# A change to a kernel

A Trainium2 kernel in Tile for eight cores. Each change is traced through the code before it is run; then its result is given, and at the end why.

## The reference

~~~python
import math
import jax, jax.numpy as jnp
from jax import lax
import numpy as np
D_MODEL = 1024
BATCH = 1
SEQ = 1024
DEPTH = 1
D_MIX = D_MODEL
D_SSM = D_MIX // 2
SSM_GROUP = 16
N_SSM_GROUPS = D_SSM // SSM_GROUP
SSM_STATE = 64
N_DIR = 2
D_FOURIER = D_MIX - D_SSM
N_FOURIER_HEADS = 4
FOURIER_HEAD_DIM = D_FOURIER // N_FOURIER_HEADS
D_FF = 2816
CONV_WIDTH = 3
RMS_EPS = 1e-6
DT_MIN = 1e-3
DT_MAX = 1e-1
kernel_name = "hymba_style_s5_fnet_convffn_encoder"
def rmsnorm(x, g):
    xf = x.astype(jnp.float32)
    y = xf * lax.rsqrt(jnp.mean(xf * xf, axis=-1, keepdims=True) + RMS_EPS)
    return (y * g.astype(jnp.float32)).astype(x.dtype)
def _ssm_combine(left, right):
    a_l, b_l = left
    a_r, b_r = right
    return a_r * a_l, a_r * b_l + b_r
def s5_direction(uf, lam_re, lam_im, log_dt, b_re, b_im, c_re, c_im, reverse):
    f32 = jnp.float32
    lam = lax.complex(lam_re.astype(f32), lam_im.astype(f32))
    dt = jnp.exp(log_dt.astype(f32))[:, None]
    lam_bar = jnp.exp(lam * dt)
    b = lax.complex(b_re.astype(f32), b_im.astype(f32))
    b_bar = ((lam_bar - 1.0) / lam)[..., None] * b
    c = lax.complex(c_re.astype(f32), c_im.astype(f32))
    bu = jnp.einsum('gph,blgh->blgp', b_bar, uf)
    a = jnp.broadcast_to(lam_bar, (1, uf.shape[1]) + lam_bar.shape)
    _, states = lax.associative_scan(_ssm_combine, (a, bu), reverse=reverse, axis=1)
    return jnp.einsum('ghp,blgp->blgh', c, states).real
def s5_mixer(u, lam_re, lam_im, log_dt, b_re, b_im, c_re, c_im, d_skip, w_glu, b_glu):
    bsz, L, _ = u.shape
    uf = u.astype(jnp.float32)
    ug = uf.reshape(bsz, L, N_SSM_GROUPS, SSM_GROUP)
    y = (s5_direction(ug, lam_re[0], lam_im[0], log_dt[0], b_re[0], b_im[0], c_re[0], c_im[0], False)
         + s5_direction(ug, lam_re[1], lam_im[1], log_dt[1], b_re[1], b_im[1], c_re[1], c_im[1], True))
    y = (y.reshape(bsz, L, D_SSM) + d_skip.astype(jnp.float32) * uf).astype(u.dtype)
    z = jax.nn.gelu(y)
    return z * jax.nn.sigmoid(z @ w_glu + b_glu)
def fourier_mixer(v, w_fourier):
    bsz, L, _ = v.shape
    vh = v.astype(jnp.float32).reshape(bsz, L, N_FOURIER_HEADS, FOURIER_HEAD_DIM)
    mixed = jnp.fft.fft2(vh, axes=(1, 3), norm='ortho').real.astype(v.dtype)
    out = jnp.einsum('blhc,hcd->blhd', mixed, w_fourier)
    return out.reshape(bsz, L, D_FOURIER)
def conv_ffn(h, w_up, conv_w, conv_b, w_down):
    L = h.shape[1]
    up = h @ w_up
    half = CONV_WIDTH // 2
    padded = jnp.pad(up, ((0, 0), (half, half), (0, 0)))
    conv = conv_b
    for k in range(CONV_WIDTH):
        conv = conv + conv_w[k] * padded[:, k:k + L]
    gate, val = jnp.split(conv, 2, axis=-1)
    return (jax.nn.gelu(gate) * val) @ w_down
def setup_float32(seed: int = 0) -> dict:
    key = jax.random.key(0)
    ks = jax.random.split(key, 24)
    f32 = jnp.float32
    G, P, H = N_SSM_GROUPS, SSM_STATE, SSM_GROUP
    def nrm(k, shape, scale):
        return jax.random.normal(k, shape, f32) * scale
    x = jax.random.normal(ks[0], (BATCH, SEQ, D_MODEL), f32)
    g_mix = 1.0 + nrm(ks[1], (DEPTH, D_MODEL), 0.02)
    w_in = nrm(ks[2], (DEPTH, D_MODEL, D_MIX), D_MODEL ** -0.5)
    ssm_lam_re = -0.5 * jnp.exp(nrm(ks[3], (DEPTH, N_DIR, G, P), 0.05))
    n_idx = jnp.arange(P, dtype=f32)
    ssm_lam_im = math.pi * n_idx + nrm(ks[4], (DEPTH, N_DIR, G, P), 0.01)
    ssm_log_dt = jax.random.uniform(ks[5], (DEPTH, N_DIR, G), f32,
                                    math.log(DT_MIN), math.log(DT_MAX))
    b_scale = (2.0 * H) ** -0.5
    ssm_b_re = nrm(ks[6], (DEPTH, N_DIR, G, P, H), b_scale)
    ssm_b_im = nrm(ks[7], (DEPTH, N_DIR, G, P, H), b_scale)
    c_scale = P ** -0.5
    ssm_c_re = nrm(ks[8], (DEPTH, N_DIR, G, H, P), c_scale)
    ssm_c_im = nrm(ks[9], (DEPTH, N_DIR, G, H, P), c_scale)
    ssm_d = nrm(ks[10], (DEPTH, D_SSM), 1.0)
    w_glu = nrm(ks[11], (DEPTH, D_SSM, D_SSM), D_SSM ** -0.5)
    b_glu = nrm(ks[12], (DEPTH, D_SSM), 0.02)
    w_fourier = nrm(ks[13], (DEPTH, N_FOURIER_HEADS, FOURIER_HEAD_DIM, FOURIER_HEAD_DIM),
                    FOURIER_HEAD_DIM ** -0.5)
    w_out = nrm(ks[14], (DEPTH, D_MIX, D_MODEL), D_MIX ** -0.5)
    g_ffn = 1.0 + nrm(ks[15], (DEPTH, D_MODEL), 0.02)
    w_up = nrm(ks[16], (DEPTH, D_MODEL, 2 * D_FF), D_MODEL ** -0.5)
    conv_w = nrm(ks[17], (DEPTH, CONV_WIDTH, 2 * D_FF), CONV_WIDTH ** -0.5)
    conv_b = nrm(ks[18], (DEPTH, 2 * D_FF), 0.02)
    w_down = nrm(ks[19], (DEPTH, D_FF, D_MODEL), D_FF ** -0.5)
    g_final = 1.0 + nrm(ks[20], (D_MODEL,), 0.02)
    return {
        "x": x, "g_mix": g_mix, "w_in": w_in,
        "ssm_lam_re": ssm_lam_re, "ssm_lam_im": ssm_lam_im, "ssm_log_dt": ssm_log_dt,
        "ssm_b_re": ssm_b_re, "ssm_b_im": ssm_b_im, "ssm_c_re": ssm_c_re, "ssm_c_im": ssm_c_im,
        "ssm_d": ssm_d, "w_glu": w_glu, "b_glu": b_glu, "w_fourier": w_fourier,
        "w_out": w_out, "g_ffn": g_ffn, "w_up": w_up, "conv_w": conv_w, "conv_b": conv_b,
        "w_down": w_down, "g_final": g_final,
    }
def reference_float32(x, g_mix, w_in, ssm_lam_re, ssm_lam_im, ssm_log_dt, ssm_b_re, ssm_b_im,
              ssm_c_re, ssm_c_im, ssm_d, w_glu, b_glu, w_fourier, w_out, g_ffn, w_up,
              conv_w, conv_b, w_down, g_final):
    h = x
    for i in range(DEPTH):
        xn = rmsnorm(h, g_mix[i])
        proj = xn @ w_in[i]
        u = proj[..., :D_SSM]
        v = proj[..., D_SSM:]
        y_ssm = s5_mixer(u, ssm_lam_re[i], ssm_lam_im[i], ssm_log_dt[i], ssm_b_re[i],
                         ssm_b_im[i], ssm_c_re[i], ssm_c_im[i], ssm_d[i], w_glu[i], b_glu[i])
        y_fft = fourier_mixer(v, w_fourier[i])
        h = h + jnp.concatenate([y_ssm, y_fft], axis=-1) @ w_out[i]
        h = h + conv_ffn(rmsnorm(h, g_ffn[i]), w_up[i], conv_w[i], conv_b[i], w_down[i])
    return rmsnorm(h, g_final)
_drawn_inputs = setup_float32
def setup_float32(seed=0):
    import zlib
    import numpy as np
    out = dict(_drawn_inputs(seed))
    spreads = {}
    factors = {'g_mix': 4.707,
     'ssm_lam_re': 8.0,
     'b_glu': 8.0,
     'g_ffn': 4.033,
     'conv_b': 4.046,
     'g_final': 2.95}
    for name, (base, spread) in spreads.items():
        noise = np.random.default_rng([zlib.crc32(name.encode()), seed]).standard_normal(out[name].shape)
        drawn = base * np.exp(spread * noise) if base else spread * noise
        out[name] = __import__('jax').numpy.asarray(drawn.astype(out[name].dtype))
    for name, factor in factors.items():
        out[name] = (out[name] * factor).astype(out[name].dtype)
    return out
def setup_inputs():
    return {k: jnp.asarray(v).astype(jnp.bfloat16) for k, v in setup_float32(0).items()}
def reference(**inputs):
    out = reference_float32(**{k: v.astype(jnp.float32) for k, v in inputs.items()})
    return jax.tree.map(lambda v: v.astype(jnp.bfloat16), out)
~~~

## The kernel

This version passes the check below. Parts that the changes do not touch are left out, as marked.

~~~python
import math
import ml_dtypes
import numpy as np
import concourse.bass as bass
from concourse import mybir
from concourse.libnrt import get_dma_mask_from_physical
from concourse.replica_groups import PhysicalAddress, logical_to_physical_core_id
AF = mybir.ActivationFunctionType
ALU = mybir.AluOpType
BF = mybir.dt.bfloat16
F32 = mybir.dt.float32
ALL = ("core_a", "core_b", "hbm")
GROUPS = [list(range(8))]
TWO_PI = 2.0 * math.pi
NFF = 11
NPRE = 4
NOWN = 3
EPS = 1e-6
MAGIC = 12582912.0
TURN = 2.0 * math.pi * (1 - 1e-6)
C_ID, C_CC, C_SC, C_IOTA, C_ALT = 0, 128, 256, 384, 512
C_END = 514
def input_shard_spec():
    return {
        "ssm_lam_re": (None, None, ALL, None),
        "ssm_lam_im": (None, None, ALL, None),
        "ssm_log_dt": (None, None, ALL),
        "ssm_b_re": (None, None, ALL, None, None),
        "ssm_b_im": (None, None, ALL, None, None),
        "ssm_c_re": (None, None, ALL, None, None),
        "ssm_c_im": (None, None, ALL, None, None),
        "ssm_d": (None, ALL),
        "w_fourier": (None, ("core_a", "core_b"), None, "hbm"),
    }
def _constants():
    c = np.zeros((128, C_END), np.float64)
    p = np.arange(128)
    c[:, C_ID : C_ID + 128] = np.eye(128)
    ang = 2 * np.pi * ((p[:, None] * p[None, :]) % 128) / 128
    c[:, C_CC : C_CC + 128] = np.cos(ang) / np.sqrt(128)
    c[:, C_SC : C_SC + 128] = np.sin(ang) / np.sqrt(128)
    c[:, C_IOTA : C_IOTA + 128] = p[None, :]
    c[:, C_ALT] = 1 / 32
    c[:, C_ALT + 1] = -1 / 32
    tok = 8 * p[:, None] + np.arange(8)[None, :]
    k = np.arange(512)
    ang = 2 * np.pi * ((tok[:, :, None] * k[None, None, :]) % 1024) / 1024
    cs = np.concatenate([np.cos(ang), np.sin(ang)], 2) / 32
    edge = np.zeros((2, 8, 130))
    edge[0, 1:, 0] = 1
    edge[1, :7, 129] = 1
    b = ml_dtypes.bfloat16
    return [np.ascontiguousarray(v).astype(b) for v in (c, cs, edge)]
def _route(arm, rank):
    base = arm.logical - arm.logical % 8
    dst = logical_to_physical_core_id(base + rank)
    return PhysicalAddress.from_phys(dst), get_dma_mask_from_physical(arm.pa.phys, dst)
def kernel(tc, ins, outs):
    nc = tc.nc
    V, S, G, T = nc.vector, nc.scalar, nc.gpsimd, nc.tensor
    out = outs[0]
    c_np, cs_np, ed_np = _constants()
    cst_d = nc.inline_tensor(c_np, "cst")
    cs_d = nc.inline_tensor(cs_np, "cstab")
    ed_d = nc.inline_tensor(ed_np, "edge")
    pid = nc.sync.partition_id()
    x_d = ins["x"]
    with tc.sbuf_pool(name="wp", bufs=1) as wp, tc.psum_pool(name="ps", bufs=8) as pp:
        def ps(shape, dt=F32):
            return pp.tile(shape, dt, tag="b", name="b")
        sp = wp
        def sb(shape, dt, name, pool=None):
            return (pool or sp).tile(shape, dt, name=name, tag=name)
        wup = [sb([128, 2, 1408], BF, f"wup{k}", wp) for k in range(8)]
        wout = sb([128, 8, 1024], BF, "wout", wp)
        wglu = sb([128, 4, 512], BF, "wglu", wp)
        cst = sb([128, C_END], BF, "cst_sb", wp)
        gfin = sb([128, 1024], BF, "gfin", wp)
        vec = sb([128, 96], F32, "vec", wp)
        bgh = sb([128, 4], F32, "bgh", wp)
        xown = sb([128, 1024], BF, "xown", wp)
        xh = sb([128, 1024], BF, "xh", wp)
        hsel = sb([128, 130], BF, "hsel", wp)
        zz = sb([64, 8, 130], BF, "zz", wp)
# ... lines 85 to 91 left out
        hT = sb([128, 8, 130], BF, "hT", wp)
        hg = sb([128, 8, 130], BF, "hg", wp)
        hn = sb([128, 8, 130], BF, "hn", wp)
        hp = sb([128, 8, 130], BF, "hp", wp)
        sq = sb([128, 8, 130], BF, "sq", wp)
        mhalf = sb([128, 8], F32, "mhalf", wp)
        dum = sb([128, 2], F32, "dum", wp)
        ident = cst[:, C_ID : C_ID + 128]
        with tc.sbuf_pool(name="fp", bufs=1) as fp:
            sp = fp
            xr = sb([128, 8, 1024], BF, "xr")
            xT = sb([128, 8, 8, 128], BF, "xT")
            ET = mybir.EngineType
            man = tc.manual_schedule(engines={ET.PE, ET.DVE, ET.Activation, ET.Pool, ET.SP})
            man.__enter__()
            pst = sb([128, 128], BF, "pst")
            ld4 = sb([128, 2], BF, "ld4")
            V.memset(pst[:], 0.0)
            V.memset(dum[:], 0.0)
            S.dma_start(out=ld4[64:68, :], in_=ins["ssm_log_dt"][0].rearrange("d g -> g d"))
            S.dma_start(
                out=pst[0:4, :].rearrange("g (d p) -> g d p", d=2),
                in_=ins["ssm_lam_re"][0].rearrange("d g p -> g d p"),
            )
            S.dma_start(
                out=pst[32:36, :].rearrange("g (d p) -> g d p", d=2),
                in_=ins["ssm_lam_im"][0].rearrange("d g p -> g d p"),
            )
            S.activation(dum[:, 0:1], dum[:, 1:2], AF.Exp)
            nc.sync.dma_start(out=cst[:], in_=cst_d[:, :])
            win = sb([128, 8, 192], BF, "win")
            w_in = ins["w_in"][0].rearrange("(k p) c -> p k c", p=128)
            wf = sb([128, 64], BF, "wf")
            gmx = sb([128, 8], BF, "gmx")
            G.dma_start(out=wf[:], in_=ins["w_fourier"][0, 0])
            nc.sync.dma_start(out=win[:, :, 64:192], in_=w_in[:, :, bass.ds((pid // 2) * 128 + 512, 128)])
            G.dma_start(out=gmx[:], in_=ins["g_mix"][0].rearrange("(k p) -> p k", p=128))
            bst = sb([128, 2, 4, 16], BF, "bst")
            for ri, nm in enumerate(("ssm_b_re", "ssm_b_im")):
                for d in range(2):
                    G.dma_start(
                        out=bst[64 * d : 64 * d + 64, ri],
                        in_=ins[nm][0, d].rearrange("g p h -> p g h"),
                    )
            cstg = sb([64, 2, 2, 64], BF, "cstg")
            for ri, nm in enumerate(("ssm_c_re", "ssm_c_im")):
                S.dma_start(
                    out=cstg[:, ri], in_=ins[nm][0].rearrange("d g h p -> (g h) d p")
                )
            xv = x_d[0].rearrange("(c j) d -> c j d", j=8)
            for j in range(8):
                nc.sync.dma_start(out=xr[:, j, :], in_=xv[:, j, :])
                if j == 1:
                    nc.sync.dma_start(out=win[:, :, 0:64], in_=w_in[:, :, bass.ds(pid * 64, 64)])
            dcol = sb([128, 4], BF, "dcol")
            dc1 = sb([16, 4], BF, "dc1")
            G.dma_start(out=dc1[:], in_=ins["ssm_d"][0].rearrange("(g h) -> h g", h=16))
            cs = sb([128, 8, 1024], BF, "cs")
            for h in range(2):
                nc.sync.dma_start(out=cs[:, 4 * h : 4 * h + 4], in_=cs_d[:, 4 * h : 4 * h + 4, :])
            nc.sync.dma_start(out=wglu[:], in_=ins["w_glu"][0].rearrange("(p k) c -> p k c", k=4))
            wo = ins["w_out"][0].rearrange("(h p k) c -> h p k c", h=2, k=4)
            for h in range(4):
                nc.sync.dma_start(
                    out=wout[:, 2 * h : 2 * h + 2], in_=wo[h // 2, :, 2 * (h % 2) : 2 * (h % 2) + 2]
                )
            vB = sb([128, 128], BF, "vB")
            half = pid % 2
            cw_rows = ins["conv_w"][0].rearrange("k c -> (k c)")
            cw_rows = cw_rows.rearrange("(q s t p) -> s q t p", s=2, t=11, p=128)
            cb_rows = ins["conv_b"][0].rearrange("(q s t p) -> s q t p", s=2, t=11, p=128)
            bgl = sb([128, 4], BF, "bgl")
            nc.sync.dma_start(out=bgl[:], in_=ins["b_glu"][0].rearrange("(p m) -> p m", m=4))
            nc.sync.dma_start(out=xown[:], in_=x_d[0, bass.ds(pid * 128, 128), :])
            V.memset(xh[:], 0.0)
            V.memset(hsel[:], 0.0)
            nc.sync.dma_start(out=xh[0:1, :], in_=x_d[0, bass.ds((pid * 128 + 1023) % 1024, 1), :])
            nc.sync.dma_start(out=xh[1:2, :], in_=x_d[0, bass.ds((pid * 128 + 128) % 1024, 1), :])
            nc.sync.dma_start(out=hsel[0:2, :].unsqueeze(1), in_=ed_d[:, bass.ds(pid, 1), :])
            for q in range(6):
                nc.sync.dma_start(
                    out=vB[11 * q : 11 * q + 11, :], in_=cw_rows[bass.ds(half, 1), q].rearrange("s t p -> (s t) p")
                )
            for q in range(2):
                nc.sync.dma_start(
                    out=vB[66 + 11 * q : 77 + 11 * q, :],
                    in_=cb_rows[bass.ds(half, 1), q].rearrange("s t p -> (s t) p"),
                )
            nc.sync.dma_start(out=vB[88:96, :], in_=ins["g_ffn"][0].rearrange("(t p) -> t p", p=128))
            nc.sync.dma_start(out=gfin[:], in_=ins["g_final"].rearrange("(o d) -> o d", o=1).to_broadcast([128, 1024]))
            wu = ins["w_up"][0].rearrange("(k p) (b s c) -> s k p b c", p=128, b=2, s=2)
            wd = ins["w_down"][0].rearrange("(s t p) c -> s t p c", s=2, p=128)
            def load_up(k):
                for b in range(2):
                    nc.sync.dma_start(
                        out=wup[k][:, b, :], in_=wu[bass.ds(half, 1), k, :, b, :].rearrange("s p c -> (s p) c")
                    )
            for k in range(NPRE):
                load_up(k)
            V.memset(ones[:], 1.0)
            V.memset(zz[:, 0, 0:1], 0.0)
            V.memset(zz[:, 7, 129:130], 0.0)
            V.memset(yf[:, 0, 0:1], 0.0)
            V.memset(yf[:, 7, 129:130], 0.0)
            V.memset(mhalf[:], -0.5)
            X = sb([128, 2, 4, 128], BF, "X")
            V.memset(X[0:64, :, :, 0:1], 0.0)
            V.memset(X[64:128, :, :, 127:128], 0.0)
            bpad = sb([128, 2, 4, 240], BF, "bpad")
            CW = sb([128, 2, 4, 17, 16], BF, "CW")
# ... lines 202 to 204 left out
            NQ = 9
# ... lines 206 to 211 left out
            tps, pjs = {}, {}
            def x_transpose(j):
                tps[j] = ps([128, 8, 128], BF)
                for k in range(8):
                    T.transpose(tps[j][:, k, :], xr[:, j, 128 * k : 128 * k + 128], ident)
            def x_square(j):
                S.activation(junk, xr[:, j, :], AF.Square, accum_out=ss[:, j : j + 1])
            def x_evict(j):
                V.tensor_copy(xT[:, j], tps[j][:])
            def rstd(h):
                s_ = slice(4 * h, 4 * h + 4)
                G.tensor_scalar(rinv[:, s_], ss[:, s_], 1.0 / 1024, EPS, ALU.mult, ALU.add)
                G.tensor_tensor(rinv[:, s_], rinv[:, s_], mhalf[:, 0:4], ALU.pow)
            def project(jp):
                pjs[jp] = ps([128, 2, 192])
                for jj in range(2):
                    for k in range(8):
                        T.matmul(
                            pjs[jp][:, jj, :], xT[:, 2 * jp + jj, k, :], Wc[:, k, :], start=k == 0, stop=k == 7
                        )
            def evict_u(jp):
                V.tensor_mul(
                    utok[:, :, 2 * jp : 2 * jp + 2, :].rearrange("c g j h -> c j g h"),
                    pjs[jp][:, :, 0:64].rearrange("c j (g h) -> c j g h", h=16),
                    rinv[:, 2 * jp : 2 * jp + 2].unsqueeze(2).unsqueeze(3).to_broadcast([128, 2, 4, 16]),
                )
            def evict_v(jp):
                for jj in range(2):
                    j = 2 * jp + jj
                    S.activation(pq[:, j, :], pjs[jp][:, jj, 64:192], AF.Identity, scale=rinv[:, j : j + 1])
# ... lines 242 to 288 left out
            AB = sb([128, 128], BF, "AB")
# ... lines 290 to 335 left out
            BSH = [128, 2, 4, 16]
# ... lines 337 to 348 left out
            BL = sb([128, 2, 4, 128], BF, "BL")
            m1 = sb([128, 2, 4, 144], BF, "m1")
            m2 = sb([128, 2, 4, 144], BF, "m2")
            SH = [128, 4, 8, 16]
            def bc_b(ri):
                return bb[:, ri].unsqueeze(2).to_broadcast(SH)
            def bc_p(ri):
                return pwb[:, ri].rearrange("p j g -> p g j").unsqueeze(3).to_broadcast(SH)
            def v4(m):
                return m[:, :, 0:128].rearrange("p g (j h) -> p g j h", h=16)
            G.tensor_mul(v4(m2[:, 0]), bc_b(1), bc_p(1))
# ... lines 360 to 388 left out
            BT = sb([128, 2, 4, 128], BF, "BT")
# ... lines 390 to 395 left out
            cc = sb([128, 2, 4, 16], F32, "cc")
# ... lines 397 to 405 left out
            U = sb([128, 4, 128], BF, "U")
            CO = sb([128, 2, 4, 8, 16], BF, "CO")
            SQ = [128, 4, NQ, 16]
            def bc_c(ri):
                return cc[:, ri].unsqueeze(2).to_broadcast(SQ)
            def bc_q(ri):
                return pw[:, ri].rearrange("p q g -> p g q").unsqueeze(3).to_broadcast(SQ)
            def v9(m):
                return m.rearrange("p g (j h) -> p g j h", h=16)
            G.tensor_mul(v9(m2[:, 0]), bc_c(1), bc_q(1))
# ... lines 416 to 420 left out
            E = sb([128, 2, 4, 128], BF, "E")
# ... lines 422 to 457 left out
            KM = sb([128, 4, 128], BF, "KM")
# ... lines 459 to 463 left out
            Z = sb([128, 2, 4, 128], BF, "Z")
            def scan(ri):
                V.tensor_tensor_scan(
                    Z[:, ri].rearrange("p g c -> p (g c)"),
                    rdec[:].rearrange("p g c -> p (g c)"),
                    zin[:, ri].rearrange("p g c -> p (g c)"),
                    0.0,
                    ALU.mult,
                    ALU.add,
                )
# ... lines 474 to 497 left out
            for j in range(8):
                T.matmul(op_[:], pq[:, j, 64:128], cs[:, j, 512:1024], start=j == 0, stop=j == 7)
            es = hT[0:64].rearrange("p a b -> p (a b)")[:, 0:513]
            os_ = hg[0:64].rearrange("p a b -> p (a b)")[:, 0:513]
            S.copy(es[:, 0:512], ep[:])
# ... lines 503 to 516 left out
            for g in range(4):
                T.matmul(y_ps[:, g, :], U[:, g, :], KM[:, g, :], start=True, stop=False)
                for ri in range(2):
                    T.matmul(
                        y_ps[:, g, :],
                        X[:, ri, g, :],
                        CO[:, ri, g].rearrange("p j h -> p (j h)"),
                        start=False,
                        stop=ri == 1,
                    )
            Zt = hn[:].rearrange("p a b -> p (a b)")[:, 0:512].rearrange("p (j g h) -> p j g h", j=8, g=4)
            S.activation(
                Zt.rearrange("c j g h -> c g j h"),
# ... lines 530 to 533 left out
            for j in (0, 7, 1, 2, 3, 4, 5, 6):
                T.matmul(
                    z_ps[j // 4][:, j % 4, :], Zt[:, j].rearrange("c g h -> c (g h)"), hid[:], start=True, stop=True
                )
            zo = zz[:, :, 1:129].rearrange("p r (c j) -> p r c j", j=8)
            S.copy(zz[:, 1:8, 0:1], z_ps[1][:, 3, 15:127:16].unsqueeze(2))
            S.copy(zz[:, 0:7, 129:130], z_ps[0][:, 0, 16:128:16].unsqueeze(2))
            V.tensor_copy(zo[:, :, :, 0:4], z_ps[0][:].rearrange("p j (r c) -> p r c j", c=16))
            S.copy(zo[:, :, :, 4:8], z_ps[1][:].rearrange("p j (r c) -> p r c j", c=16))
            man.__exit__(None, None, None)
            vps = ps([128, 96], BF)
            T.transpose(vps[:], vB[0:96, :], cst[0:96, C_ID : C_ID + 96])
            V.tensor_copy(vec[:], vps[:])
            S.mul(bgh[:], bgl[:], 0.5)
            with tc.collective(replica_groups=GROUPS, shared_outs=[fP[:], zP[:]], sems=2) as cc:
                for n, (dst, src) in enumerate(((fP, yf), (zP, zz))):
                    inc = cc.remote_dma_broadcast_einops(
                        dst[:], src[:], remote_sem=cc.sems[n], rearrange="R (P Q) S F -> S (R P) Q F",
                        sizes={"Q": 4},
                    )
                    cc.wait_inc(cc.sems[n], inc.ins.remote_sem_inc() if hasattr(inc, "ins") else inc, acquire=[dst[:]])
            for k in range(NPRE, 8):
                G.memset(wup[k][0:1, :, 0:1], 0.0)
                load_up(k)
        with tc.sbuf_pool(name="lp", bufs=1, reuse_waits="tile") as lp:
            wdn = []
            def load_dn(t):
                G.memset(wdn[t][0:1, 0:1], 0.0)
                nc.sync.dma_start(out=wdn[t][:], in_=wd[bass.ds(half, 1), t].rearrange("s p c -> (s p) c"))
            for t in range(NFF):
                wdn.append(sb([128, 1024], BF, f"wdn{t}", lp))
            for t in range(5):
                load_dn(t)
            gath = sb([128, 8, 1024], BF, "gath", lp)
            hb = [ps([128, 3, 130]) for _ in range(3)]
            def hps(m):
                return hb[m // 3][:, m % 3, :]
            for m in range(8):
                T.matmul(
                    hps(m), xh[:, 128 * m : 128 * m + 128], hsel[:], start=m % 3 == 0, stop=False,
                    skip_group_check=True,
                )
                T.matmul(
                    hps(m)[:, 1:129], xown[:, 128 * m : 128 * m + 128], ident, start=False, stop=False,
                    skip_group_check=True,
                )
            for k in range(4):
                for m in range(8):
                    T.matmul(
                        hps(m), wout[:, 4 + k, 128 * m : 128 * m + 128], fP[:, k, :], start=False, stop=False,
                        skip_group_check=True,
                    )
            for m in range(4):
                g_ps = ps([128, 130])
                for k in range(4):
                    T.matmul(g_ps[:], wglu[:, k, m:512:4], zP[:, k, :], start=k == 0, stop=k == 3)
                S.activation(gt[:, m, :], g_ps[:], AF.Tanh, bias=bgh[:, m : m + 1], scale=1.0)
                V.scalar_tensor_tensor(zg[:, m], gt[:, m], 1.0, zP[:, m], ALU.add, ALU.mult)
            for m in range(8):
                for k in range(4):
                    T.matmul(
                        hps(m), wout[:, k, 128 * m : 128 * m + 128], zg[:, k, :], start=False, stop=k == 3,
                        skip_group_check=True,
                    )
                S.activation(sq[:, m, :], hps(m), AF.Square)
                V.tensor_scalar_mul(hg[:, m, :], hps(m), vec[:, 88 + m : 89 + m])
            s_ps = ps([128, 2])
            rh = sb([128, 2], F32, "rh", wp)
            V.memset(rh[:], 1.0)
            for m in range(8):
                T.matmul(s_ps[:, 0:1], sq[:, m, 0:128], ones[:, 0:1], start=m == 0, stop=m == 7)
                T.matmul(
                    s_ps[0:2, 1:2], sq[:, m, 128:130], ones[:, 0:1], start=False, stop=m == 7, skip_group_check=True
                )
            V.tensor_scalar(rh[:, 0:1], s_ps[:, 0:1], 1.0 / 1024, EPS, ALU.mult, ALU.add)
            V.tensor_scalar(rh[0:2, 1:2], s_ps[0:2, 1:2], 1.0 / 1024, EPS, ALU.mult, ALU.add)
            G.tensor_tensor(rh[:], rh[:], mhalf[:, 0:2], ALU.pow)
            dgh = sb([128, 130], BF, "dgh", wp)
            V.tensor_scalar_mul(dgh[:, 0:128], ident, rh[:, 0:1])
            V.tensor_scalar_mul(dgh[0:2, 128:130], cst[0:2, C_ID : C_ID + 2], rh[0:2, 1:2])
            rb_ps = ps([128, 130])
            T.matmul(rb_ps[:, 0:128], ones[:], dgh[:, 0:128], start=True, stop=True)
            T.matmul(rb_ps[:, 128:130], ones[0:2, :], dgh[0:2, 128:130], start=True, stop=True)
            rbs = sb([128, 130], BF, "rbs", wp)
            V.tensor_copy(rbs[:], rb_ps[:])
            for q in range(4):
                V.tensor_mul(
                    hn[:, 2 * q : 2 * q + 2, :], hg[:, 2 * q : 2 * q + 2, :],
                    rbs[:].unsqueeze(1).to_broadcast([128, 2, 130]),
                )
            for m in range(8):
                S.copy(hT[:, m, :], hps(m))
            def to_peer(cc, dst, src):
                for arm in tc.SwitchCoreId([mybir.EngineType.Pool], n=128):
                    pa, mask = _route(arm, (arm.logical % 8) ^ 1)
                    cc.remote_dma(
                        dst, src, remote_sem=cc.sems[0], pid=pa.pnc, routing_id=pa.rid, dma_engine_mask=mask
                    )
                cc.wait_inc(cc.sems[0], 16, acquire=[dst])
            with tc.collective(
                replica_groups=GROUPS, shared_outs=[hp[:]], sems=1, alternate_barrier_sems=True
            ) as cc:
                to_peer(cc, hp[:], hn[:])
            op = lp
            o_ps = [ps([128, 512]) for _ in range(4)]
            for t in range(5, NFF):
                load_dn(t)
            ps_out = sb([128, 1024], BF, "ps_out", lp)
            ps_in = sb([128, 1024], BF, "ps_in", lp)
            def ffn(i, src, acc, first, last):
                u_p = ps([128, 2, 130])
                for b in range(2):
                    for k in range(8):
                        T.matmul(
                            u_p[:, b, :], wup[k][:, b, 128 * i : 128 * i + 128], src[:, k, :],
                            start=k == 0, stop=k == 7,
                        )
                cv = op.tile([128, 2, 128], F32, tag="cv", name="cv", bufs=3)
                ga = op.tile([128, 128], F32, tag="ga", name="ga", bufs=3)
                hh = op.tile([128, 128], BF, tag="hh", name="hh", bufs=3)
                for b in range(2):
                    t = i + 11 * b
                    S.activation(
                        cv[:, b, :], u_p[:, b, 1:129], AF.Identity,
                        bias=vec[:, 66 + t : 67 + t], scale=vec[:, 22 + t : 23 + t],
                    )
                    V.scalar_tensor_tensor(
                        cv[:, b, :], u_p[:, b, 0:128], vec[:, t : t + 1], cv[:, b, :], ALU.mult, ALU.add
                    )
                    V.scalar_tensor_tensor(
                        cv[:, b, :], u_p[:, b, 2:130], vec[:, 44 + t : 45 + t], cv[:, b, :], ALU.mult, ALU.add
                    )
                S.activation(ga[:], cv[:, 0, :], AF.Gelu_apprx_tanh)
                V.tensor_mul(hh[:], ga[:], cv[:, 1, :])
                for h in range(2):
                    T.matmul(
                        acc[h][:], hh[:], wdn[i][:, 512 * h : 512 * h + 512], start=first, stop=last,
                        skip_group_check=True,
                    )
            for i in range(NOWN):
                ffn(i, hn, o_ps[0:2], i == 0, False)
            for i in range(NFF):
                ffn(i, hp, o_ps[2:4], i == 0, i == NFF - 1)
            S.copy(ps_out[:, 0:512], o_ps[2][:])
            V.tensor_copy(ps_out[:, 512:1024], o_ps[3][:])
            with tc.collective(
                replica_groups=GROUPS, shared_outs=[ps_in[:]], sems=1, alternate_barrier_sems=True
            ) as cc:
                to_peer(cc, ps_in[:], ps_out[:])
            for i in range(NOWN, NFF):
                if i == NOWN:
                    for h in range(2):
                        for m in range(4):
                            T.matmul(
                                o_ps[h][:, 128 * m : 128 * m + 128], hT[:, 4 * h + m, 1:129], ident,
                                start=False, stop=False, skip_group_check=True,
                            )
                if i == NFF - 1:
                    for h in range(2):
                        T.matmul(
                            o_ps[h][:], ident, ps_in[:, 512 * h : 512 * h + 512], start=False, stop=False,
                            skip_group_check=True,
                        )
                ffn(i, hn, o_ps[0:2], False, i == NFF - 1)
            fs = op.tile([128, 2], F32, name="fs")
            jf = op.tile([128, 1024], BF, name="jf")
            og = op.tile([128, 1024], F32, name="og")
            for h in range(2):
                c = slice(512 * h, 512 * h + 512)
                S.activation(jf[:, c], o_ps[h][:], AF.Square, scale=1.0 / 32, accum_out=fs[:, h : h + 1])
                V.tensor_mul(og[:, c], o_ps[h][:], gfin[:, c])
            fr = op.tile([128, 1], F32, name="fr")
            V.scalar_tensor_tensor(fr[:], fs[:, 0:1], EPS, fs[:, 1:2], ALU.add, ALU.add)
            G.tensor_tensor(fr[:], fr[:], mhalf[:, 0:1], ALU.pow)
            of = op.tile([128, 1024], BF, name="of")
            V.tensor_scalar_mul(of[:, 0:640], og[:, 0:640], fr[:])
            S.mul(of[:, 640:1024], og[:, 640:1024], fr[:])
            with tc.collective(
                replica_groups=GROUPS, shared_outs=[gath[:]], sems=7, alternate_barrier_sems=True
            ) as cc:
                for arm in tc.SwitchCoreId([ET.Pool, ET.SP], n=128):
                    r = arm.logical % 8
                    if r:
                        pa, mask = _route(arm, 0)
                        cc.remote_dma(
                            gath[:, r, :], of[:], remote_sem=cc.sems[r - 1], pid=pa.pnc, routing_id=pa.rid,
                            dma_engine_mask=mask,
                        )
                    else:
                        cc.wait_entry_barrier(synchronizes=[gath[:]])
                        nc.sync.dma_start(out=out[0, 0:128, :], in_=of[:])
                        for q in (2, 1, 3, 4, 6, 5, 7):
                            src = logical_to_physical_core_id(arm.logical + q)
                            n = bin(get_dma_mask_from_physical(src, arm.pa.phys)).count("1")
                            cc.wait_inc(cc.sems[q - 1], n, acquire=[gath[:, q, :]])
                            nc.sync.dma_start(out=out[0, 128 * q : 128 * q + 128, :], in_=gath[:, q, :])
~~~

## The check

Each version is built for the chip and then run in the instruction-level simulator with its race detector on. The run must end, and the outputs must be finite and agree with the reference within bounds. A version can fail by a data race, a semaphore race, a deadlock, NaN or inf, wrong values, a read of memory that it has not written, or a refusal by the build. The simulator fills memory that was never written with NaN and refuses most reads of bytes that still belong to an earlier tile. Tile gives a tile its slot at its first write; tiles of one tag take their slots in the order in which the code first writes them, while other ready work may be reordered; a deadlock over slots is found when the kernel is built.

## Change 1, to the kernel above

~~~diff
--- before.py
+++ after.py
@@ -13,8 +13,9 @@
 GROUPS = [list(range(8))]
 TWO_PI = 2.0 * math.pi
 NFF = 11
-NPRE = 4
-NOWN = 3
+NPRE = 5
+NOWN = 4
+NDN = 4
 EPS = 1e-6
 MAGIC = 12582912.0
 TURN = 2.0 * math.pi * (1 - 1e-6)
@@ -147,37 +148,41 @@
             dc1 = sb([16, 4], BF, "dc1")
             G.dma_start(out=dc1[:], in_=ins["ssm_d"][0].rearrange("(g h) -> h g", h=16))
             cs = sb([128, 8, 1024], BF, "cs")
-            for h in range(2):
-                nc.sync.dma_start(out=cs[:, 4 * h : 4 * h + 4], in_=cs_d[:, 4 * h : 4 * h + 4, :])
-            nc.sync.dma_start(out=wglu[:], in_=ins["w_glu"][0].rearrange("(p k) c -> p k c", k=4))
-            wo = ins["w_out"][0].rearrange("(h p k) c -> h p k c", h=2, k=4)
-            for h in range(4):
-                nc.sync.dma_start(
-                    out=wout[:, 2 * h : 2 * h + 2], in_=wo[h // 2, :, 2 * (h % 2) : 2 * (h % 2) + 2]
-                )
             vB = sb([128, 128], BF, "vB")
             half = pid % 2
             cw_rows = ins["conv_w"][0].rearrange("k c -> (k c)")
             cw_rows = cw_rows.rearrange("(q s t p) -> s q t p", s=2, t=11, p=128)
             cb_rows = ins["conv_b"][0].rearrange("(q s t p) -> s q t p", s=2, t=11, p=128)
             bgl = sb([128, 4], BF, "bgl")
-            nc.sync.dma_start(out=bgl[:], in_=ins["b_glu"][0].rearrange("(p m) -> p m", m=4))
-            nc.sync.dma_start(out=xown[:], in_=x_d[0, bass.ds(pid * 128, 128), :])
             V.memset(xh[:], 0.0)
             V.memset(hsel[:], 0.0)
-            nc.sync.dma_start(out=xh[0:1, :], in_=x_d[0, bass.ds((pid * 128 + 1023) % 1024, 1), :])
-            nc.sync.dma_start(out=xh[1:2, :], in_=x_d[0, bass.ds((pid * 128 + 128) % 1024, 1), :])
-            nc.sync.dma_start(out=hsel[0:2, :].unsqueeze(1), in_=ed_d[:, bass.ds(pid, 1), :])
+            small = [
+                (bgl[:], ins["b_glu"][0].rearrange("(p m) -> p m", m=4)),
+                (hsel[0:2, :].unsqueeze(1), ed_d[:, bass.ds(pid, 1), :]),
+                (xh[0:1, :], x_d[0, bass.ds((pid * 128 + 1023) % 1024, 1), :]),
+                (xh[1:2, :], x_d[0, bass.ds((pid * 128 + 128) % 1024, 1), :]),
+            ]
             for q in range(6):
-                nc.sync.dma_start(
-                    out=vB[11 * q : 11 * q + 11, :], in_=cw_rows[bass.ds(half, 1), q].rearrange("s t p -> (s t) p")
-                )
+                small.append((vB[11 * q : 11 * q + 11, :], cw_rows[bass.ds(half, 1), q].rearrange("s t p -> (s t) p")))
             for q in range(2):
-                nc.sync.dma_start(
-                    out=vB[66 + 11 * q : 77 + 11 * q, :],
-                    in_=cb_rows[bass.ds(half, 1), q].rearrange("s t p -> (s t) p"),
-                )
-            nc.sync.dma_start(out=vB[88:96, :], in_=ins["g_ffn"][0].rearrange("(t p) -> t p", p=128))
+                small.append(
+                    (vB[66 + 11 * q : 77 + 11 * q, :], cb_rows[bass.ds(half, 1), q].rearrange("s t p -> (s t) p"))
+                )
+            small.append((vB[88:96, :], ins["g_ffn"][0].rearrange("(t p) -> t p", p=128)))
+            def load_small(n):
+                for _ in range(n):
+                    o, i = small.pop(0)
+                    nc.sync.dma_start(out=o, in_=i)
+            for h in range(2):
+                nc.sync.dma_start(out=cs[:, 4 * h : 4 * h + 4], in_=cs_d[:, 4 * h : 4 * h + 4, :])
+                load_small(3)
+            nc.sync.dma_start(out=wglu[:], in_=ins["w_glu"][0].rearrange("(p k) c -> p k c", k=4))
+            load_small(1)
+            wo = ins["w_out"][0].rearrange("(h p k) c -> h p k c", h=2, k=4)
+            for h in (1, 0):
+                nc.sync.dma_start(out=wout[:, 4 * h : 4 * h + 4], in_=wo[h])
+                load_small(3)
+            nc.sync.dma_start(out=xown[:], in_=x_d[0, bass.ds(pid * 128, 128), :])
             nc.sync.dma_start(out=gfin[:], in_=ins["g_final"].rearrange("(o d) -> o d", o=1).to_broadcast([128, 1024]))
             wu = ins["w_up"][0].rearrange("(k p) (b s c) -> s k p b c", p=128, b=2, s=2)
             wd = ins["w_down"][0].rearrange("(s t p) c -> s t p c", s=2, p=128)
@@ -553,18 +558,20 @@
                     )
                     cc.wait_inc(cc.sems[n], inc.ins.remote_sem_inc() if hasattr(inc, "ins") else inc, acquire=[dst[:]])
             for k in range(NPRE, 8):
-                G.memset(wup[k][0:1, :, 0:1], 0.0)
+                G.tensor_copy(wup[k][0:1, :, 0:1], zz[0:1, 0:2, 1:2])
                 load_up(k)
         with tc.sbuf_pool(name="lp", bufs=1, reuse_waits="tile") as lp:
             wdn = []
             def load_dn(t):
-                G.memset(wdn[t][0:1, 0:1], 0.0)
+                if t >= NDN:
+                    G.tensor_copy(wdn[t][0:1, 0:1], hn[0:1, 7, 0:1])
                 nc.sync.dma_start(out=wdn[t][:], in_=wd[bass.ds(half, 1), t].rearrange("s p c -> (s p) c"))
             for t in range(NFF):
                 wdn.append(sb([128, 1024], BF, f"wdn{t}", lp))
-            for t in range(5):
+            for t in range(NDN):
                 load_dn(t)
-            gath = sb([128, 8, 1024], BF, "gath", lp)
+            ga0 = sb([128, 8, 512], BF, "ga0", lp)
+            ga1 = sb([128, 8, 257], F32, "ga1", lp)
             hb = [ps([128, 3, 130]) for _ in range(3)]
             def hps(m):
                 return hb[m // 3][:, m % 3, :]
@@ -634,13 +641,15 @@
                 replica_groups=GROUPS, shared_outs=[hp[:]], sems=1, alternate_barrier_sems=True
             ) as cc:
                 to_peer(cc, hp[:], hn[:])
+            man = tc.manual_schedule(engines={ET.PE})
+            man.__enter__()
             op = lp
             o_ps = [ps([128, 512]) for _ in range(4)]
-            for t in range(5, NFF):
+            for t in range(NDN, NFF):
                 load_dn(t)
             ps_out = sb([128, 1024], BF, "ps_out", lp)
             ps_in = sb([128, 1024], BF, "ps_in", lp)
-            def ffn(i, src, acc, first, last):
+            def up(i, src, own):
                 u_p = ps([128, 2, 130])
                 for b in range(2):
                     for k in range(8):
@@ -650,7 +659,10 @@
                         )
                 cv = op.tile([128, 2, 128], F32, tag="cv", name="cv", bufs=3)
                 ga = op.tile([128, 128], F32, tag="ga", name="ga", bufs=3)
-                hh = op.tile([128, 128], BF, tag="hh", name="hh", bufs=3)
+                if own:
+                    hh = op.tile([128, 128], BF, name=f"ho{i}")
+                else:
+                    hh = op.tile([128, 128], BF, tag="hh", name="hh", bufs=4)
                 for b in range(2):
                     t = i + 11 * b
                     S.activation(
@@ -665,65 +677,85 @@
                     )
                 S.activation(ga[:], cv[:, 0, :], AF.Gelu_apprx_tanh)
                 V.tensor_mul(hh[:], ga[:], cv[:, 1, :])
+                return hh
+            def down(i, hh, o, h, first, last):
+                T.matmul(
+                    o[:], hh[:], wdn[i][:, 512 * h : 512 * h + 512], start=first, stop=last, skip_group_check=True
+                )
+            ho, hq = {}, {}
+            def down_peer(i):
                 for h in range(2):
-                    T.matmul(
-                        acc[h][:], hh[:], wdn[i][:, 512 * h : 512 * h + 512], start=first, stop=last,
-                        skip_group_check=True,
-                    )
+                    down(i, hq[i], o_ps[2 + h], h, i == 0, i == NFF - 1)
             for i in range(NOWN):
-                ffn(i, hn, o_ps[0:2], i == 0, False)
+                ho[i] = up(i, hn, True)
             for i in range(NFF):
-                ffn(i, hp, o_ps[2:4], i == 0, i == NFF - 1)
+                hq[i] = up(i, hp, False)
+                if i >= 2:
+                    down_peer(i - 2)
+            for i in range(2):
+                ho[NOWN + i] = up(NOWN + i, hn, True)
+                down_peer(NFF - 2 + i)
             S.copy(ps_out[:, 0:512], o_ps[2][:])
             V.tensor_copy(ps_out[:, 512:1024], o_ps[3][:])
+            man.__exit__(None, None, None)
             with tc.collective(
                 replica_groups=GROUPS, shared_outs=[ps_in[:]], sems=1, alternate_barrier_sems=True
             ) as cc:
                 to_peer(cc, ps_in[:], ps_out[:])
-            for i in range(NOWN, NFF):
-                if i == NOWN:
-                    for h in range(2):
-                        for m in range(4):
-                            T.matmul(
-                                o_ps[h][:, 128 * m : 128 * m + 128], hT[:, 4 * h + m, 1:129], ident,
-                                start=False, stop=False, skip_group_check=True,
-                            )
-                if i == NFF - 1:
-                    for h in range(2):
+            man = tc.manual_schedule(engines={ET.PE})
+            man.__enter__()
+            for i in range(NOWN + 2, NFF):
+                ho[i] = up(i, hn, True)
+            S.activation(dum[:, 0:1], ho[NFF - 1][:, 0:1], AF.Sqrt, scale=0.0)
+            og0 = op.tile([128, 512], BF, name="og0")
+            og1 = op.tile([128, 512], F32, name="og1")
+            fs = op.tile([128, 2], F32, name="fs")
+            jf = op.tile([128, 512], BF, name="jf")
+            for h in range(2):
+                for m in range(4):
+                    T.matmul(
+                        o_ps[h][:, 128 * m : 128 * m + 128], hT[:, 4 * h + m, 1:129], ident,
+                        start=m == 0, stop=False, skip_group_check=True,
+                    )
+                for i in range(NFF):
+                    if i == NFF - 1:
                         T.matmul(
                             o_ps[h][:], ident, ps_in[:, 512 * h : 512 * h + 512], start=False, stop=False,
                             skip_group_check=True,
                         )
-                ffn(i, hn, o_ps[0:2], False, i == NFF - 1)
-            fs = op.tile([128, 2], F32, name="fs")
-            jf = op.tile([128, 1024], BF, name="jf")
-            og = op.tile([128, 1024], F32, name="og")
-            for h in range(2):
-                c = slice(512 * h, 512 * h + 512)
-                S.activation(jf[:, c], o_ps[h][:], AF.Square, scale=1.0 / 32, accum_out=fs[:, h : h + 1])
-                V.tensor_mul(og[:, c], o_ps[h][:], gfin[:, c])
-            fr = op.tile([128, 1], F32, name="fr")
-            V.scalar_tensor_tensor(fr[:], fs[:, 0:1], EPS, fs[:, 1:2], ALU.add, ALU.add)
-            G.tensor_tensor(fr[:], fr[:], mhalf[:, 0:1], ALU.pow)
-            of = op.tile([128, 1024], BF, name="of")
-            V.tensor_scalar_mul(of[:, 0:640], og[:, 0:640], fr[:])
-            S.mul(of[:, 640:1024], og[:, 640:1024], fr[:])
+                    down(i, ho[i], o_ps[h], h, False, i == NFF - 1)
+                S.activation(jf[:], o_ps[h][:], AF.Square, scale=1.0 / 32, accum_out=fs[:, h : h + 1])
+                V.tensor_mul((og0, og1)[h][:], o_ps[h][:], gfin[:, 512 * h : 512 * h + 512])
+            ms = op.tile([128, 1], F32, name="ms")
+            of1 = op.tile([128, 257], F32, name="of1")
+            fr = of1[:, 256:257]
+            V.scalar_tensor_tensor(ms[:], fs[:, 0:1], EPS, fs[:, 1:2], ALU.add, ALU.add)
+            S.activation(ms[:], ms[:], AF.Sqrt)
+            V.reciprocal(fr, ms[:])
+            V.tensor_scalar_mul(of1[:, 0:256].bitcast(BF), og1[:], fr)
+            man.__exit__(None, None, None)
             with tc.collective(
-                replica_groups=GROUPS, shared_outs=[gath[:]], sems=7, alternate_barrier_sems=True
+                replica_groups=GROUPS, shared_outs=[ga0[:], ga1[:]], sems=7, alternate_barrier_sems=True
             ) as cc:
-                for arm in tc.SwitchCoreId([ET.Pool, ET.SP], n=128):
+                for arm in tc.SwitchCoreId([ET.Pool, ET.SP, ET.DVE], n=128):
                     r = arm.logical % 8
                     if r:
                         pa, mask = _route(arm, 0)
-                        cc.remote_dma(
-                            gath[:, r, :], of[:], remote_sem=cc.sems[r - 1], pid=pa.pnc, routing_id=pa.rid,
-                            dma_engine_mask=mask,
-                        )
+                        for dst, src in ((ga0, og0), (ga1, of1)):
+                            cc.remote_dma(
+                                dst[:, r, :], src[:], remote_sem=cc.sems[r - 1], pid=pa.pnc, routing_id=pa.rid,
+                                dma_engine_mask=mask,
+                            )
                     else:
-                        cc.wait_entry_barrier(synchronizes=[gath[:]])
-                        nc.sync.dma_start(out=out[0, 0:128, :], in_=of[:])
-                        for q in (2, 1, 3, 4, 6, 5, 7):
+                        cc.wait_entry_barrier(synchronizes=[ga0[:], ga1[:]])
+                        def finish_rows(q, a, b):
+                            rows = slice(128 * q, 128 * q + 128)
+                            nc.sync.dma_start(out=out[0, rows, 512:1024], in_=b[:, 0:256].bitcast(BF))
+                            V.tensor_scalar_mul(a, a, b[:, 256:257])
+                            nc.sync.dma_start(out=out[0, rows, 0:512], in_=a)
+                        finish_rows(0, og0[:], of1[:])
+                        for q in (1, 3, 5, 4, 7, 2, 6):
                             src = logical_to_physical_core_id(arm.logical + q)
                             n = bin(get_dma_mask_from_physical(src, arm.pa.phys)).count("1")
-                            cc.wait_inc(cc.sems[q - 1], n, acquire=[gath[:, q, :]])
-                            nc.sync.dma_start(out=out[0, 128 * q : 128 * q + 128, :], in_=gath[:, q, :])
+                            cc.wait_inc(cc.sems[q - 1], 2 * n, acquire=[ga0[:, q, :], ga1[:, q, :]])
+                            finish_rows(q, ga0[:, q, :], ga1[:, q, :])
~~~

### Trace

1. The hunks, in order.
 - Constants: `NPRE` 4→5, `NOWN` 3→4, new `NDN = 4`.
 - Loads: small SP loads go into a list `small`, drained by `load_small` between the `cs`, `wglu` and `wout` loads. `wout` goes as two halves and `xown` comes later.
 - Gates: the `wup` gate copies from `zz`. The `wdn` gate copies from `hn`, and only for `t >= NDN`.
 - Gather: `gath` becomes `ga0` [128,8,512] BF and `ga1` [128,8,257] F32.
 - FFN: `ffn` splits into `up` and `down`. Own results stay in `ho0`..`ho10`, peer results in tag `hh` with 4 slots, with PE under `manual_schedule`.
 - Final norm: the residual starts `o_ps[0:2]`. A Sqrt and a reciprocal replace the pow. `og0`, `og1`, `of1`, `ms` are new.
 - Last collective: two remote DMAs per rank on one semaphore, `2 * n` waited, DVE joins the switch, and rank 0 scales the low halves.

2. Does `small` drain exactly? It holds 4 + 6 + 2 + 1 = 13 entries. The calls are 3+3 around `cs`, 1 after `wglu`, 3+3 around `wout`: 13. `hsel` and `xh` are memset in code before the DMAs that write their rows. Access patterns are built at append, so the changing `q` does no harm. All 96 rows of `vB` are covered: 66 conv rows, 22 bias rows, 8 `g_ffn` rows. `wo[h]` is [128,4,1024], matching `wout[:, 4 * h : 4 * h + 4]`, with the same k mapping as the four quarter loads.

3. Could SP, manually ordered in this region, block itself? The `hsel` DMA waits for a DVE memset. The move leaves the relative order of the printed DVE instructions unchanged, and these memsets wait for no later SP load. `load_up(4)` writes its own tile. No cycle is seen.

4. `G.tensor_copy(wup[k][0:1, :, 0:1], zz[0:1, 0:2, 1:2])` has shape [1,2,1] on both sides, BF in SBUF, legal for GpSimd. `zz[..., 1]` is column c=0, j=0 of `zo`, written by `V.tensor_copy(zo[:, :, :, 0:4], ...)`. For `wdn`, `hn[0:1, 7, 0:1]` is [1,1]. Its last write is the q=3 `V.tensor_mul`, and the t=4..10 loads follow that in code. The seeded byte is then overwritten by the DMA.

5. For t=0..3 the DMA itself is now the first writer of `wdn[t]`, in space that `fp` held. Can it land too early? Pool `lp` has `reuse_waits="tile"`, and Tile makes the first writer wait for the releases of the older tiles, DMA or not. Those releases hang on readers traced earlier, which need nothing from `wdn`. Closed.

6. Space in `lp`, per partition:
 - gather: 16384 → 8192 + 8224 (+32);
 - `ho`: 11·256 = +2816;
 - `hh`: +256;
 - `og`: 4096 → 1024 + 2048 (−1024);
 - `of`: 2048 → `of1` 1028 (about −1020);
 - `jf`: −1024.

 The net is about +36 bytes plus rounding. The full total cannot be formed from the printed lines, and the growth is small.

7. Do the `ho` tiles share slots? `op.tile([128, 128], BF, name=f"ho{i}")` gives no tag. If the default were literally the Python variable `hh`, ho0..ho3, alive to the end, would share tag `hh` with the peer results. The names are explicit and distinct, and a default derived from the name gives eleven tags. The printed code does not fix the default where a name is given. A per-tile name is the natural key, so this stays a small residual risk.

8. Tag `hh` and PE order. Trips: up(0); up(1); up(2), then down_peer(0); up(3), down_peer(1); up(4), down_peer(2). hq[4] takes hq[0]'s slot, released by down_peer(0), which PE runs before the matmuls of up(4). Middle trip: hq[7] needs down_peer(3), run after up(5). Last: hq[10] needs down_peer(6), run after up(8). The tail runs ho[4], down_peer(9), ho[5], down_peer(10). All eleven peer terms appear once, start at 0 and stop at 10. Own units are 0..3, 4..5, 6..10: all eleven.

9. PSUM slots. Eight one-bank slots share tag `b`. o_ps[2] and o_ps[3] are first written at down_peer(0). o_ps[0] and o_ps[1] are first written only after the last u_p. In between, u_p tiles rotate through the rest. A u_p is released by its ACT and DVE readers. Those need `cv`, `ga` and `hh` slots, which are freed by operations already ahead on PE or DVE. `hb` is released by the hT copies, traced before up(0). After the peer copies, o_ps[2:4] are released as well. No cycle.

10. Accumulation in o_ps[h]. The m=0 matmul has start=True and writes columns 0:128. By the Trainium skill's PSUM page it clears the bits of the whole bank on the written quadrants, all four here. So m=1..3 with start=False overwrite their disjoint columns, and the i=0 `down` then adds across all 512. `ps_in` is added once at i=10 and the last down stops. There are no stale bytes, and each term enters once. For h=1 PE writes the other bank while ACT and DVE read h=0. Accesses by PE, ACT and DVE to the same bank, within one tile `o_ps[h]`, are ordered by Tile.

11. Final values. `fs` sums (o/32)², thus the mean over 1024 once both halves are added. `ms` = mean + EPS, then Sqrt, then reciprocal, equals the old power of −0.5. The preload `S.activation(dum[:, 0:1], ho[NFF - 1][:, 0:1], AF.Sqrt, scale=0.0)` evaluates Sqrt of zero, and no later line shown reads `dum`. `og0` in BF adds one bf16 rounding before scaling, about 2^-9 relative, beside an output that is bf16 anyway.

12. `of1`: columns 0:256 hold 512 BF values by bitcast, and column 256 holds `fr`. The scale reads column 256 and writes 0:256, which are disjoint. Each 256·4 = 1024 bytes equals 512·2. All 257 words are written before sending. A finite bf16 upper half cannot form an F32 NaN. `fr` is F32 [128,1], a legal pointer scalar, and Tile orders the reciprocal before the reader on DVE.

13. Semaphores. Sender r issues two DMAs, `ga0` and `ga1`, on `sems[r - 1]`, each adding one per engine in its mask. The replaced wait was n for one DMA, so `2 * n` is the exact total. Two DMAs share one semaphore, and the Trainium skill's DMA page warns that a partial count can be met by the later DMA. Here the only wait is for the whole sum, so both must have landed. Seven semaphores serve r = 1..7, and the list (1,3,5,4,7,2,6) names each once.

14. Rank 0's arm. `finish_rows` sends `b[:, 0:256].bitcast(BF)` to columns 512:1024, scales `a` in place on DVE with an identical access pattern, then sends `a`. `acquire` covers both slices, so DVE and SP are ordered behind the wait. The second DMA depends on the DVE write. On rank 0 `og0` is not a remote source, so the in-place scale meets no reader. On other ranks it is read only by the remote DMA. DVE is listed in `SwitchCoreId([ET.Pool, ET.SP, ET.DVE], n=128)`. The entry barrier names both destinations. HWDGE copies are BF to BF, so no cast.

15. Weighing. No certain fault was met. The riskiest new access is rank 0's in-place scaling of `ga0[:, q, :]`, closed by `cc.wait_inc(cc.sems[q - 1], 2 * n, acquire=[ga0[:, q, :], ga1[:, q, :]])`. What remains is the untagged `ho` naming, and builder acceptance of the bitcast slices. The forecast is a pass.

Verdict before the run: it passes the check (chance of passing: 80 in 100).

### Result

The version passed the check.

## Why change 1 passed

A near version produced NaN or inf:

~~~text
concourse.bass_interp.WorkerFailure: Worker process crashed during simulation: 5 (exit code 1), 6 (exit code 1), 7 (exit code 1), 8 (exit code 1)
Worker 5 raised bass_rust.NonfiniteError: of1_1914 has 1 nan elements, 0.0015199416342412452%
(The other workers' errors are in this exception's `raised`, and on stderr.)
~~~

From that version to this one:

~~~diff
--- before.py
+++ after.py
@@ -572,5 +572,5 @@
                 load_dn(t)
             ga0 = sb([128, 8, 512], BF, "ga0", lp)
-            ga1 = sb([128, 8, 514], BF, "ga1", lp)
+            ga1 = sb([128, 8, 257], F32, "ga1", lp)
             hb = [ps([128, 3, 130]) for _ in range(3)]
             def hps(m):
@@ -728,10 +728,10 @@
                 V.tensor_mul((og0, og1)[h][:], o_ps[h][:], gfin[:, 512 * h : 512 * h + 512])
             ms = op.tile([128, 1], F32, name="ms")
-            of1 = op.tile([128, 514], BF, name="of1")
-            fr = of1[:, 512:514].bitcast(F32)
+            of1 = op.tile([128, 257], F32, name="of1")
+            fr = of1[:, 256:257]
             V.scalar_tensor_tensor(ms[:], fs[:, 0:1], EPS, fs[:, 1:2], ALU.add, ALU.add)
             S.activation(ms[:], ms[:], AF.Sqrt)
             V.reciprocal(fr, ms[:])
-            V.tensor_scalar_mul(of1[:, 0:512], og1[:], fr)
+            V.tensor_scalar_mul(of1[:, 0:256].bitcast(BF), og1[:], fr)
             man.__exit__(None, None, None)
             with tc.collective(
@@ -751,6 +751,6 @@
                         def finish_rows(q, a, b):
                             rows = slice(128 * q, 128 * q + 128)
-                            nc.sync.dma_start(out=out[0, rows, 512:1024], in_=b[:, 0:512])
-                            V.tensor_scalar_mul(a, a, b[:, 512:514].bitcast(F32))
+                            nc.sync.dma_start(out=out[0, rows, 512:1024], in_=b[:, 0:256].bitcast(BF))
+                            V.tensor_scalar_mul(a, a, b[:, 256:257])
                             nc.sync.dma_start(out=out[0, rows, 0:512], in_=a)
                         finish_rows(0, og0[:], of1[:])
~~~

The place that could most easily have broken is the tile that carries two kinds of data: 512 bf16 results and one fp32 scale per row. The printed code declares it fp32, `of1 = op.tile([128, 257], F32, name="of1")`, writes the scale as a plain fp32 column, `fr = of1[:, 256:257]`, and views only the results as bf16, `of1[:, 0:256].bitcast(BF)`.

The near version declared it `[128, 514], BF` and wrote the scale through `of1[:, 512:514].bitcast(F32)`. In a read that takes no bitcast, such as the remote DMA's `src[:]`, the halves of an fp32 number then count as two bf16 elements, and the low half is arbitrary mantissa bits. A half with all eight exponent bits set and a nonzero fraction reads as NaN. The message names `of1_1914` with 1 nan element at 0.00152 %, which is 1 in 128·514 = 65792, so the check saw a read of the whole tile through a bf16 view, which is its declared dtype only because that read takes no bitcast. The element is not named, but the passing version computes the same bytes and its outputs are finite, so the NaN is not among the 512 results of a row and lies in a half of `fr`. It is the low half, since a NaN upper half would make the scale itself NaN.

In fp32, each word of two results takes its exponent from the upper bf16, so finite results give finite words. The rule comes from the message and the dtypes. The bytes are the same in both versions, so the near version's NaN would likely not exist on a chip (not run).

The doubled wait is sound too: two sends per rank on one semaphore, `2 * n` announced.

The trace in hindsight. The forecast was right. Step 12 decided it: "A finite bf16 upper half cannot form an F32 NaN" is the property the near version lacked, though the step did not ask what a read of the scale through a bf16 view would do. Step 13 closes the shared semaphore correctly, by the full sum. Step 7 rested on a guess about how a named, untagged tile gets its tag; the pass settles that no slot deadlock arises. Step 5 rested on builder behaviour for the first write of `wdn[0]` to `wdn[3]`, and step 6 could form no total; the build accepted both. The pass also settles acceptance of the bitcast slices, doubted in step 15, for the build and the simulator; no run on a chip is shown.

To carry over. When a change packs an fp32 value beside bf16 data in one tile, check the dtype of each view through which the tile is read (the declared one where the read takes no bitcast): a finiteness check that goes by the view's dtype can see NaN in half of an fp32 word read as bf16, while finite bf16 pairs read as fp32 stay finite.
